# A change to a kernel

A Trainium2 kernel in Tile. Each change is traced through the code before it is run; then its result is given, and at the end why.

## The inputs

From the reference program:

~~~python
D_MODEL = 1024
BATCH = 1
SEQ = 512
DEPTH = 1
MEM_LEN = 256
EPS = 1e-6
SSD_HEADS = 16
SSD_HEAD_DIM = 64
SSD_WIDTH = SSD_HEADS * SSD_HEAD_DIM
SSD_GROUPS = 4
SSD_STATE = 128
CONV_WIDTH = 4
SSD_CHUNK = 128
CONV_CH = SSD_WIDTH + 2 * SSD_GROUPS * SSD_STATE
DA_HEADS = 8
DA_HEAD_DIM = 64
DA_V_DIM = 2 * DA_HEAD_DIM
DA_WIDTH = DA_HEADS * DA_V_DIM
Q_BLOCK = 128
NUM_BUCKETS = 32
MAX_DISTANCE = 128
IN_SIZES = (SSD_WIDTH, CONV_CH, SSD_HEADS, DA_WIDTH, DA_WIDTH, DA_WIDTH)
IN_WIDTH = SSD_WIDTH + CONV_CH + SSD_HEADS + 3 * DA_WIDTH
MIX_WIDTH = SSD_WIDTH + DA_WIDTH
CROSS_HEADS = 4
CROSS_HEAD_DIM = D_MODEL // CROSS_HEADS
D_FF = 2816
N_ATTN_HEADS = 8
HEAD_DIM = 64
ATTN_WIDTH = N_ATTN_HEADS * HEAD_DIM
CONV_GROUPS = 8
CONV_WIDTH_2 = 512
CONV_K = 3
D_FF_2 = 4 * D_MODEL
PLE_DIM = 256
SPLIT_SIZES = (ATTN_WIDTH, ATTN_WIDTH, ATTN_WIDTH, CONV_WIDTH_2, CONV_WIDTH_2, CONV_WIDTH_2, D_MODEL, D_MODEL)
D_IN = sum(SPLIT_SIZES)
_drawn_inputs = setup_inputs
def setup_inputs(seed=0):
    out = dict(first_inputs(seed))
    for name, value in second_inputs(seed + 1).items():
        if name != "x":
            out[name + "_2"] = value
    return out
def setup_inputs(seed=0):
    import zlib
    import numpy as np
    out = dict(_drawn_inputs(seed))
    spreads = {}
    factors = {'norm_ffn1_w': 3.701,
     'conv_b': 5.553,
     'd_skip': 5.176,
     'ssd_norm_w': 3.892,
     'subln_w': 4.89,
     'norm_cross_w': 8.0,
     'norm_mem_w': 8.0,
     'norm_ffn2_w': 6.735,
     'g_ple_2': 23.659}
    for name, (base, spread) in spreads.items():
        noise = np.random.default_rng([zlib.crc32(name.encode()), seed]).standard_normal(out[name].shape)
        drawn = base * np.exp(spread * noise) if base else spread * noise
        out[name] = __import__('jax').numpy.asarray(drawn.astype(out[name].dtype))
    for name, factor in factors.items():
        out[name] = (out[name] * factor).astype(out[name].dtype)
    return out
~~~

## The kernel

This version passes the check below. Parts that the changes do not touch are left out, as marked.

~~~python
import math
from contextlib import ExitStack
import numpy as np
import concourse.bass as bass
from concourse import mybir
F32 = mybir.dt.float32
F32R = mybir.dt.float32r
AF = mybir.ActivationFunctionType
ALU = mybir.AluOpType
AX = mybir.AxisListType
PSUM = bass.MemoryType.PSUM
DRAM = bass.MemoryType.DRAM
P = 128
T = 512
D = 1024
KD = 8
MEM = 256
# ... lines 18 to 50 left out
def constants():
# ... lines 52 to 56 left out
    ones = np.ones((P, P), np.float32)
# ... lines 58 to 60 left out
    oh = np.zeros((33, 640), np.float32)
    b = bucket(n)
    ok = n >= 0
    oh[b[ok], j[ok]] = 1.0
# ... lines 65 to 67 left out
class Stream:
    def __init__(self, k, dram):
        self.k = k
        self.dram = dram
        self.spec = []
        self.chunk = -1
        self.used = CHUNK
        self.raw = None
        self.loaded = 0
        self.ahead = []
# ... lines 78 to 82 left out
    def take(self, name, k0, nk, c0, nc_):
# ... lines 84 to 95 left out
        hi = k.wp.tile([P, HALF], F32R, tag="whi", bufs=k.WB, name=k.nm("whi"))
        lo = k.wp.tile([P, HALF], F32R, tag="wlo", bufs=k.WB, name=k.nm("wlo"))
        nc.scalar.copy(out=hi[:, :n], in_=s)
# ... lines 99 to 102 left out
    def pack(self, inputs, nchunks):
        out = np.zeros((nchunks, P, CHUNK), np.float32)
        for ch, off, name, k0, nk, c0, nc_ in self.spec:
            if isinstance(name, tuple):
                name, cols = name
            else:
                cols = range(c0, c0 + nc_)
            a = inputs[name]
            a = a.reshape(a.shape[-2], a.shape[-1])
            blk = a[k0 * P:(k0 + nk) * P, list(cols)].reshape(nk, P, nc_)
            out[ch, :, off:off + nk * nc_] = blk.transpose(1, 0, 2).reshape(P, nk * nc_)
        return out
class Chain:
# ... lines 116 to 121 stand in the diff
        self.ah = [k.t(k.ap_, T, f"{tags[0]}{i}", dt=F32R)[:, :n] for i in range(KD)]
        self.al = [k.t(k.ap_, T, f"{tags[1]}{i}", dt=F32R)[:, :n] for i in range(KD)]
        self.at = [None] * KD
        self.sq = SumSq(k, n) if stats else None
        self.rst = self.rsb = None
        self.rsb_at = None
    def tile(self, m, x, lag=3.0):
        k = self.k
        k.split_scaled(x, self.gain(m), self.ah[m], self.al[m])
        if self.sq:
            self.sq.add(x)
        self.at[m] = k.clk + lag
        if m == KD - 1 and self.sq:
            k.spawn(self.chain(), lag)
    def first(self, x):
        k = self.k
        for i in range(KD):
            k.split_scaled(x[i], self.gain(i), self.ah[i], self.al[i])
            self.at[i] = 0.9 * i
        def squares():
            for i in range(KD):
                self.sq.add(x[i])
            k.nc.vector.tensor_copy(out=k.ident_r, in_=k.ident)
            yield 14.0
            yield from self.chain()
        k.spawn(squares(), 1.0)
    def ready(self, i):
        return self.at[i] is not None and self.at[i] <= self.k.clk
    def chain(self):
        k = self.k
        nt = self.n // P
        ps = self.sq.colsum()
        r = k.rs_tok(ps, nt, D)
        yield 2.2
        rsb = k.bcast_tok(r, nt)
        self.rst = r
        self.rsb = rsb
    def have(self):
        return self.rsb is not None
class SumSq:
# ... lines 162 to 183 stand in the diff
    ACCB = 4
    MISCB = 4
    def __init__(self, tc, I, O, dbg=None):
        self.tc, self.nc, self.I, self.O = tc, tc.nc, I, O
        self.cnt = 0
        self.dbg = dbg or {}
        self.clk = 0.0
        self.chains = []
    def nm(self, s):
        self.cnt += 1
        return f"{s}_{self.cnt}"
    def spawn(self, gen, delay=0.0):
        c = Chain(gen, self.clk + delay)
        self.chains.append(c)
        return c
    def step(self, ch):
        try:
            ch.ready = self.clk + next(ch.gen)
        except StopIteration:
            ch.done = True
            self.chains.remove(ch)
    def drive(self, main):
        while True:
            ch = next((c for c in self.chains if c.ready <= self.clk), None)
# ... lines 208 to 217 left out
        while self.chains:
            ch = min(self.chains, key=lambda c: c.ready)
            self.clk = max(self.clk, ch.ready)
            self.step(ch)
    def until(self, cond):
        while not cond():
            yield IDLE
    def d(self, label, base):
        return base + DELAY.get(label, 0.0)
    def drain(self, chains):
        yield from self.until(lambda: all(c.done for c in chains))
    def mm(self, out, lhsT, rhs, start, stop):
        ins = self.nc.tensor.matmul(out, lhsT=lhsT, rhs=rhs, start=start, stop=stop,
                                    skip_group_check=True)
        self.pin(ins)
        n = 1
        for s in rhs.shape[1:]:
            n *= s
        self.clk += max(n, P) / 2400.0 * (4 if rhs.dtype == F32 else 1)
# ... lines 237 to 241 left out
    def acc(self):
        return self.pp.tile([P, T], F32, tag="acc", bufs=self.ACCB, name=self.nm("acc"))
    def misc(self):
        return self.pp.tile([P, T], F32, tag="misc", bufs=self.MISCB, name=self.nm("misc"))
    def t(self, pool, n, tag, bufs=None, dt=F32):
        shape = [P] + (list(n) if isinstance(n, (list, tuple)) else [n])
        kw = {} if bufs is None else dict(bufs=bufs)
        return pool.tile(shape, dt, tag=tag, name=self.nm(tag), **kw)
    def col(self, name, j=0):
        c = COL0[name] + j
        return self.cols[:, c:c + 1]
    def gain(self, name):
        return lambda m: self.col(name, m)
# ... lines 255 to 257 left out
    def stt(self, out, in0, scalar, in1, op0, op1):
        self.nc.vector.scalar_tensor_tensor(out=out, in0=in0, scalar=scalar, in1=in1,
                                            op0=op0, op1=op1)
    def tt(self, out, in0, in1, op):
        self.nc.vector.tensor_tensor(out=out, in0=in0, in1=in1, op=op)
    def split(self, src, hi, lo):
        self.nc.scalar.copy(out=hi, in_=src)
        self.tt(lo, src, hi.bitcast(F32), ALU.subtract)
    def split_scaled(self, src, scale, hi, lo):
        self.nc.scalar.activation(out=hi, in_=src, func=AF.Copy, scale=scale)
        self.stt(lo, src, scale, hi.bitcast(F32), ALU.mult, ALU.subtract)
    def mm3(self, ps, sh, sl, mh, ml, first, last):
        self.mm(ps, sh, mh, first, False)
        self.mm(ps, sh, ml, False, False)
        self.mm(ps, sl, mh, False, last)
    def lins(self, items, G=2):
        open_, full, idx = [], [], 0
        while open_ or full or idx < len(items):
            if full and ("pre" not in full[0] or full[0]["pre"]()):
                o = full.pop(0)
                o["evac"](o["ps"])
                continue
            go = next((o for o in open_ if o["ready"](o["k"])), None)
            if go is None:
                if idx < len(items) and len(open_) < G and len(open_) + len(full) < self.ACCB:
                    o = dict(items[idx])
# ... lines 284 to 290 stand in the diff
                    yield IDLE
                continue
            k = go["k"]
            wh, wl = go["w"]
            self.mm3(go["ps"], wh[:, k], wl[:, k], go["ah"][k], go["al"][k], k == 0,
                     k == go["nk"] - 1)
            go["k"] += 1
            if go["k"] == go["nk"]:
# ... lines 299 to 304 stand in the diff
    def lin_n(self, name, c0, ah, al, nt, evac):
        wide = isinstance(name, tuple)
        slabs = []
        for k0, nk in ((0, 3), (3, 3), (6, 2)) if wide else ((0, 4), (4, 4)):
            w = self.W.take(name, k0, nk, c0, 272 if wide else 256)
            slabs += [(w[0][:, k], w[1][:, k]) for k in range(nk)]
        per = 1 if wide else 2
        for c in range(nt):
            if c % per == 0:
                ps = self.acc()
            o = ps[:, :272] if wide else ps[:, (c % 2) * 256:(c % 2) * 256 + 256]
            for k in range(KD):
                wh, wl = slabs[k]
                self.mm3(o, ah[k][:, c * P:(c + 1) * P], al[k][:, c * P:(c + 1) * P],
                         wh, wl, k == 0, k == KD - 1)
                if k % 2:
                    yield
            if wide:
                evac(o, c)
            elif c % 2 == 1 or c == nt - 1:
                for cc in range(c - c % 2, c + 1):
                    evac(ps[:, (cc % 2) * 256:(cc % 2) * 256 + 256], cc)
    def rsqrt(self, out, in_, n):
        self.nc.gpsimd.tensor_tensor(out=out, in0=in_, in1=self.mhalf[:, :n], op=ALU.pow)
    def rs_tok(self, ps, nt, width, tag="rst"):
        v = self.t(self.sp, 4, "rsv", 2)
        self.nc.vector.tensor_scalar(out=v[:, :nt], in0=ps, scalar1=1.0 / width, scalar2=EPS,
                                     op0=ALU.mult, op1=ALU.add)
# ... lines 333 to 339 stand in the diff
        self.tt(rl[:, :nt], r[:, :nt], rh[:, :nt].bitcast(F32), ALU.subtract)
        ps = self.misc()
        for c in range(nt):
# ... lines 343 to 349 stand in the diff
        if name in self.dbg:
            for k, t in enumerate(tiles):
                self.nc.sync.dma_start(out=self.dbg[name][k * P:(k + 1) * P, :], in_=t)
    def build(self):
        tc, nc, I = self.tc, self.nc, self.I
        with ExitStack() as es:
            self.pp = es.enter_context(tc.tile_pool(name="pp", bufs=1, space=PSUM))
            self.cp = es.enter_context(tc.tile_pool(name="cp", bufs=1))
            self.sp = es.enter_context(tc.tile_pool(name="sp", bufs=1))
            self.xp = es.enter_context(tc.tile_pool(name="xp", bufs=1))
            self.ap_ = es.enter_context(tc.tile_pool(name="ap", bufs=1))
            self.wp = es.enter_context(tc.tile_pool(name="wp", bufs=1))
            self.dp = es.enter_context(tc.tile_pool(name="dp", bufs=1, space=DRAM))
            self.W = Stream(self, I["w"])
            self.drive(self.main())
    def main(self):
        nc, I = self.nc, self.I
        self.cols = self.cp.tile([P, NCOLS], F32, name="cols")
        nc.scalar.dma_start(out=self.cols, in_=I["cols"])
# ... lines 369 to 376 left out
        self.ident, self.tri, self.low, self.strict, self.ones = (mats[:, i] for i in range(5))
# ... lines 378 to 380 left out
        nx = Norm(self, self.gain("norm_ffn1_w"))
        nx.first(x)
        with self.tc.tile_pool(name="bt", bufs=1) as bp:
# ... lines 384 to 394 left out
    def residual(self, nxt, scale=None, last=True):
        x = self.x
        def make(m):
            def evac(ps):
                if scale is None:
                    self.tt(x[m], ps, x[m], ALU.add)
                else:
                    self.stt(x[m], ps, scale, x[m], ALU.mult, ALU.add)
                if nxt is not None:
                    nxt.tile(m, x[m])
            return evac
        return make
    def ffn(self, nx, w_in, w_out, make_next):
        tc, nc = self.tc, self.nc
        with tc.tile_pool(name=self.nm("ff"), bufs=1) as fp:
            f0 = 0
            for nf in (8, 8, 6):
                hh, hl, ht = [None] * nf, [None] * nf, [None] * nf
                items = []
                def gate(i, st):
                    def evac(ps):
                        g = self.t(fp, T, "g", 2)
                        self.tt(g, ps, nx.rsb, ALU.mult)
                        nc.scalar.activation(out=g, in_=g, func=AF.Silu)
                        st["g"] = g
                    return evac
                def up(i, st):
                    def evac(ps):
                        u = self.t(fp, T, "u", 2)
                        self.tt(u, ps, nx.rsb, ALU.mult)
                        self.tt(u, u, st["g"], ALU.mult)
                        hh[i], hl[i] = self.t(fp, T, "hh", 12, F32R), self.t(fp, T, "hl", 12, F32R)
                        self.split(u, hh[i], hl[i])
                        ht[i] = self.clk + 3.5
                    return evac
                for i in range(nf):
                    st = {}
# ... lines 432 to 439 left out
                yield from self.lins([
                    self.item(w_out, m * P, hh, hl, mk(m), k0=f0, nk=nf,
                              ready=lambda k: ht[k] <= self.clk) for m in range(KD)])
                f0 += nf
    def mixer(self):
        tc, nc, x, I = self.tc, self.nc, self.x, self.I
        nx = self.nx
        with ExitStack() as es:
            mp = es.enter_context(tc.tile_pool(name="mx", bufs=1))
# ... lines 449 to 451 left out
            with tc.tile_pool(name="y32", bufs=1) as yp:
# ... lines 453 to 457 left out
                        def evac(ps, c, blk=blk):
                            nc.scalar.activation(out=v[:, c, blk * 256:blk * 256 + 256], in_=ps,
                                                 func=AF.Copy, scale=nx.rst[:, c:c + 1])
                        yield from self.lin_n("w_in_mix", 5136 + blk * 256, nx.ah, nx.al, 4, evac)
                    yield from self.drain(chains)
                self.yp = es.enter_context(tc.tile_pool(name="yhl", bufs=1, side="right"))
# ... lines 464 to 488 left out
        nc, I = self.nc, self.I
        oh = bp.tile([33, 640], F32, name="oh")
        nc.scalar.dma_start(out=oh, in_=I["oh"])
        rb = bp.tile([33, 8], F32, name="rb")
# ... lines 493 to 506 left out
        tc, nc, I = self.tc, self.nc, self.I
        mm = self.mm
        ah, al = nx.ah, nx.al
# ... lines 510 to 517 left out
        have = {}
# ... lines 519 to 554 left out
            def evac(ps):
                u = self.t(sp, T + 4, "u", 2)
                nc.gpsimd.memset(u[:, 0:4], 0.0)
                self.tt(u[:, 4:], ps, nx.rsb, ALU.mult)
                c = out
                nc.scalar.activation(out=c, in_=u[:, 4:], func=AF.Identity,
                                     scale=self.col("conv_w", 48 + j), bias=self.col("conv_b", j))
                for i in range(3):
                    self.stt(c, u[:, 1 + i:1 + i + T], self.col("conv_w", 16 * i + j), c,
                             ALU.mult, ALU.add)
# ... lines 565 to 672 left out
            def evac(ps, c):
                nc.scalar.activation(out=zs[:, c], in_=ps[:, :256], func=AF.Copy,
                                     scale=nx.rst[:, c:c + 1])
                if g == 0:
                    nc.scalar.activation(out=raw[:, c], in_=ps[:, 256:], func=AF.Copy,
                                         scale=nx.rst[:, c:c + 1])
# ... lines 679 to 692 left out
    def diff(self, ap, nx, v):
# ... lines 694 to 705 left out
        def block(h, i, qs, ks, kl, bt, po, r0, on, done):
# ... lines 707 to 709 left out
            for c in range(2):
# ... lines 711 to 720 left out
                nc.scalar.activation(out=lg[:, c], in_=lg[:, c], func=AF.Exp,
                                     bias=mx[:, c:c + 1], accum_out=sm[:, c:c + 1])
# ... lines 723 to 741 left out
            for i in range(4):
                nc.scalar.activation(out=on[:, i], in_=po[:, i * P:(i + 1) * P], func=AF.Square,
                                     scale=r0[:, i:i + 1], accum_out=yss[:, i:i + 1])
            rv, rr = self.t(ap, 4, "rv", 2), self.t(ap, 4, "rr", 2)
# ... lines 746 to 749 left out
            for i in range(4):
                nc.scalar.activation(out=on[:, i], in_=po[:, i * P:(i + 1) * P], func=AF.Copy,
                                     scale=rr[:, i:i + 1])
# ... lines 753 to 759 left out
        for h in range(8):
            st = {}
# ... lines 762 to 783 left out
    def stack_q(self, pool, q):
        nc = self.nc
        qs = [self.t(pool, T, f"qs{c}", 2, F32R) for c in range(2)]
        a, b = slice(0, 64), slice(64, 128)
        for s, me, ot in ((qs[0], a, b), (qs[1], b, a)):
            nc.scalar.copy(out=s[me], in_=q[me])
            self.tt(s[ot], q[me], s[me].bitcast(F32), ALU.subtract)
        return qs
    def stack_k(self, pool, k):
        nc = self.nc
        ks = [self.t(pool, T, f"ks{c}", 2, F32R) for c in range(2)]
        kl = self.t(pool, T, "kl", 2, F32R)
        a, b = slice(0, 64), slice(64, 128)
        for s, me, ot in ((ks[0], a, b), (ks[1], b, a)):
            nc.scalar.copy(out=s[me], in_=k[me])
            nc.gpsimd.tensor_copy(out=s[ot], in_=s[me])
            self.tt(kl[me], k[me], s[me].bitcast(F32), ALU.subtract)
        return ks, kl
    def cross(self):
        tc, nc, x, I = self.tc, self.nc, self.x, self.I
        with ExitStack() as es:
            cp = es.enter_context(tc.tile_pool(name="ca", bufs=1))
# ... lines 806 to 833 stand in the diff
        yield from self.lins([self.item("w_ck", m * P, mh, ml, key(m), n=MEM,
                                        pre=lambda: "b" in st) for m in range(KD)])
        for blk in range(4):
            def evac(ps, c, blk=blk):
                s_ = slice(blk * 256, blk * 256 + 256)
                self.split_scaled(ps, st["r"][:, c:c + 1], vh[:, c, s_], vl[:, c, s_])
            yield from self.lin_n("w_cv", blk * 256, mh, ml, 2, evac)
    def cross2(self, cp, kh, kl, vh, vl):
        nc, x = self.nc, self.x
        nx = self.nx
        oh, ol, ot = [None] * KD, [None] * KD, [None] * KD
        def block(h, i, qh, ql, pt, done):
            s_ = slice(i * P, (i + 1) * P)
            ps = self.misc()
            for j in range(2):
                self.mm3(ps[:, :MEM], qh[j][:, s_], ql[j][:, s_], kh[2 * h + j], kl[2 * h + j],
                         j == 0, j == 1)
            mx, sm = self.t(cp, 1, "mx", 4), self.t(cp, 1, "sm", 4)
            nc.vector.tensor_reduce(out=mx, in_=ps[:, :MEM], axis=AX.X, op=ALU.max, negate=True)
            p = self.t(cp, MEM, "p", 4)
            nc.scalar.activation(out=p, in_=ps[:, :MEM], func=AF.Exp, bias=mx, accum_out=sm)
# ... lines 855 to 861 left out
            done.append(i)
            if len(done) < 4:
                return
            ph, pl = [], []
            for b in range(2):
                a, l = self.t(cp, T, "ph", 2, F32R), self.t(cp, T, "pl", 2, F32R)
                self.split(pt[b], a, l)
                ph.append(a)
                pl.append(l)
            yield self.d("y12", 2.2)
            for e in range(2):
                ps = self.misc()
                s_ = slice(h * 256 + e * P, h * 256 + e * P + P)
                for b in range(2):
                    self.mm3(ps, vh[:, b, s_], vl[:, b, s_], ph[b], pl[b], b == 0, b == 1)
                t_ = 2 * h + e
                oh[t_], ol[t_] = self.t(cp, T, f"oh{t_}", dt=F32R), self.t(cp, T, f"ol{t_}", dt=F32R)
# ... lines 879 to 884 stand in the diff
            ql = [self.t(cp, T, "ql", 4, F32R) for _ in range(2)]
            def query(j):
                def evac(ps):
                    q32 = self.t(cp, T, "q32", 2)
                    self.stt(q32, ps, 1.0 / 16, nx.rsb, ALU.mult, ALU.mult)
# ... lines 890 to 896 stand in the diff
        self.nx = Norm(self, self.gain("norm_ffn2_w"))
        mk = self.residual(self.nx)
        yield from self.lins([
            self.item("w_co", m * P, oh, ol, mk(m),
                      ready=lambda k: ot[k] is not None and ot[k] <= self.clk)
            for m in range(KD)], G=self.WB - 1)
        yield from self.drain(chains)
    def block2(self):
# ... lines 905 to 918 stand in the diff
                    def evac(ps):
                        g = self.t(mp, T, "ga", 4)
                        self.tt(g, ps, nx.rsb, ALU.mult)
                        sgs[m, j] = g
                    return evac
                return [self.item("w_in_2", 3072 + j * D + m * P, nx.ah, nx.al, gate(j))
                        for j in range(2)]
            with tc.tile_pool(name="st", bufs=1) as bp:
                chains = yield from self.stick(bp, nx, oh, ol, ot, ch, cl, ct)
                yield from self.lins(gates(0) + gates(1))
# ... lines 929 to 983 stand in the diff
            for k in range(2):
                nc.sync.dma_start(out=pe[k], in_=I["pT"][k * P:(k + 1) * P, :])
                self.split(pe[k], ph[k], pl[k])
            def ple(m):
# ... lines 988 to 1059 stand in the diff
        ah, al = nx.ah, nx.al
        nlow, nones = self.t(bp, P, "nlow", dt=F32R), self.t(bp, P, "nones", dt=F32R)
        for o, i in ((nlow, self.low), (nones, self.ones)):
            nc.vector.tensor_scalar(out=o, in0=i, scalar1=-1.0, scalar2=None, op0=ALU.mult)
        v = self.t(bp, [4, T], "v")
        nc.scalar.preload_act_table_set("natural_log_exp_and_others")
        def head(j, c, qs, ks, kl, po, done):
            hi = slice(c * 64, c * 64 + 64)
            L = {}
            Z = {}
            h = 2 * j + c
            def logits(b):
                n = T - P * b
                pz = Z[b] = self.misc()
                kb = slice(b * P, (b + 1) * P)
                mm(pz[:, :n], ks[c][:, kb], qs[c][:, b * P:], True, False)
                mm(pz[:, :n], kl[hi, kb], qs[c][hi, b * P:], False, False)
                e = self.t(bp, T, "e", 2)
                nc.scalar.activation(out=e[:, :n], in_=pz[:, :n], func=AF.Abs)
                nc.scalar.activation(out=e[:, :n], in_=e[:, :n], func=AF.Exp, scale=-1.0)
# ... lines 1080 to 1126 left out
        for j in range(4):
            st = {}
# ... lines 1129 to 1139 left out
            if j == 0:
                for blk in range(2):
                    def evac(ps, c, blk=blk):
                        nc.scalar.activation(out=v[:, c, blk * 256:blk * 256 + 256], in_=ps,
                                             func=AF.Copy, scale=nx.rst[:, c:c + 1])
# ... lines 1145 to 1153 left out
            def ecu(ps):
# ... lines 1155 to 1157 left out
                nc.scalar.activation(out=t1, in_=u[:, 2:], func=AF.Copy,
                                     scale=self.col("w_conv_2", 8 + j))
# ... lines 1160 to 1171 left out
    def __init__(self, k):
        self.k = k
        self.gg = k.t(k.sp, KD, "gg")
        c = lambda n: k.cols[:, COL0[n]:COL0[n] + KD]
        k.tt(self.gg, c("norm_final_w"), c("g_pre_mix_2"), ALU.mult)
        self.base = Norm(k, lambda m: self.gg[:, m:m + 1], stats=False)
        self.ah, self.al = self.base.ah, self.base.al
        self.s1 = SumSq(k)
        self.s2 = SumSq(k, scale=k.gain("norm_final_w"))
        self.rsb = self.rst = None
    def tile(self, m, x):
        self.base.tile(m, x)
        self.s1.add(x)
        self.s2.add(x)
        if m == KD - 1:
            self.k.spawn(self.chain(), 3.0)
    def ready(self, i):
        return self.base.ready(i)
    def have(self):
        return self.rsb is not None
# ... lines 1192 to 1196 left out
        r2 = k.t(k.sp, 4, "r2")
        k.tt(r2, p2, rf, ALU.mult)
        k.tt(r2, r2, rf, ALU.mult)
        r2 = k.rs_tok(r2, 4, D, "r2o")
        rr = k.t(k.sp, 4, "rr")
# ... lines 1202 to 1205 left out
        self.rst, self.rsb = rr, k.bcast_tok(rr, 4)
# ... lines 1207 to 1222 left out
SHAPES = {"xT": (D, T), "memT": (D, MEM), "pT": (256, T), "w": (NCHUNKS, P, CHUNK),
# ... lines 1224 to 1230 left out
    I = {n: nc.dram_tensor(n, s, F32, kind="ExternalInput").ap() for n, s in SHAPES.items()}
    O = {"outT": nc.dram_tensor("outT", (D, T), F32, kind="ExternalOutput").ap()}
# ... lines 1233 to 1239 left out
~~~

## The check

Each version is built for the chip and then run in the instruction-level simulator with its race detector on. The run must end, and the outputs must be finite and agree with the reference within bounds. A version can fail by a data race, a semaphore race, a deadlock, NaN or inf, wrong values, a read of memory that it has not written, or a refusal by the build. The simulator fills memory that was never written with NaN and refuses most reads of bytes that still belong to an earlier tile. Tile gives a tile its slot at its first write; tiles of one tag take their slots in the order in which the code first writes them, while other ready work may be reordered; a deadlock over slots is found when the kernel is built. The race detector takes semaphore waits and drains, with what follows from them, as order. Queue order serves between TensorE's matmuls and transposes, except in the row-tile case below; on another engine it does not order a compute instruction's write after an earlier compute instruction's read, whatever the distance. It also counts as data races, when nothing orders them, two engines on one PSUM bank and 32-partition quadrant, reads included; two matmuls from different row tiles of one tiling mode into one bank and quadrant; and two Pool instructions in which different Q7 cores both read or both write the same 16 partitions, the cores being counted from each operand's start partition. A wait on an engine's compute instruction covers its earlier compute instructions. Most reads of SBUF or PSUM bytes last written under another tensor's name are refused, padding included.

## Change 1, to the kernel above

~~~diff
--- before.py
+++ after.py
@@ -116,6 +116,13 @@
     def __init__(self, gen, ready):
         self.gen, self.ready, self.done = gen, ready, False
 IDLE = "idle"
+def bind(f, h):
+    return lambda *a: f(*a, h=h)
+class Sl:
+    def __init__(self, tiles, sl):
+        self.tiles, self.sl = tiles, sl
+    def __getitem__(self, k):
+        return self.tiles[k][:, self.sl]
 class Norm:
     def __init__(self, k, gain, tags=("ah", "al"), n=T, stats=True):
         self.k, self.gain, self.n = k, gain, n
@@ -162,22 +169,53 @@
     def __init__(self, k, n=T, scale=None):
         self.k, self.n, self.scale, self.i = k, n, scale, 0
         self.acc = k.t(k.sp, T, "ss", 2)
-    def add(self, x):
-        k, n = self.k, self.n
-        sc = 1.0 if self.scale is None else self.scale(self.i)
-        q = self.acc if self.i == 0 else k.t(k.sp, T, "sq", 1)
-        k.nc.scalar.activation(out=q[:, :n], in_=x, func=AF.Square, scale=sc)
-        if self.i:
-            k.tt(self.acc[:, :n], self.acc[:, :n], q[:, :n], ALU.add)
-        self.i += 1
-    def colsum(self):
+    def add(self, x, i=None, sl=None):
         k = self.k
-        nt = self.n // P
+        if i is None:
+            i, self.i = self.i, self.i + 1
+        sl = sl or slice(0, self.n)
+        sc = 1.0 if self.scale is None else self.scale(i)
+        q = self.acc[:, sl] if i == 0 else k.t(k.sp, T, "sq", 1)[:, sl]
+        k.nc.scalar.activation(out=q, in_=x, func=AF.Square, scale=sc)
+        if i:
+            k.tt(self.acc[:, sl], self.acc[:, sl], q, ALU.add)
+    def colsum(self, c0=0, nt=None):
+        k = self.k
+        nt = nt or self.n // P
         ps = k.misc()
         for c in range(nt):
-            k.mm(ps[:, c:c + 1], lhsT=self.acc[:, c * P:(c + 1) * P], rhs=k.ones[:, 0:1],
-                 start=True, stop=True)
+            k.mm(ps[:, c:c + 1], lhsT=self.acc[:, (c0 + c) * P:(c0 + c + 1) * P],
+                 rhs=k.ones[:, 0:1], start=True, stop=True)
         return ps[:, :nt]
+HT = T // 2
+HS = (slice(0, HT), slice(HT, T))
+class HalfNorm:
+    def __init__(self, k, gain):
+        self.k, self.gain = k, gain
+        self.ah = [k.t(k.ap_, T, f"ah{i}", dt=F32R) for i in range(KD)]
+        self.al = [k.t(k.ap_, T, f"al{i}", dt=F32R) for i in range(KD)]
+        self.at = [[None] * KD for _ in range(2)]
+        self.sq = SumSq(k)
+        self.rst, self.rsb = [None] * 2, [None] * 2
+    def tile(self, m, h, x, lag):
+        k = self.k
+        k.split_scaled(x, self.gain(m), self.ah[m][:, HS[h]], self.al[m][:, HS[h]])
+        self.at[h][m] = k.clk + lag
+    def squares(self, h, x):
+        k = self.k
+        for m in range(KD):
+            self.sq.add(x[m][:, HS[h]], m, HS[h])
+        yield k.d("hn1", 3.0)
+        ps = self.sq.colsum(2 * h, 2)
+        r = k.rs_tok(ps, 2, D, f"rst{h}")
+        yield k.d("hn2", 2.2)
+        self.rsb[h] = k.bcast_tok(r, 2, f"rsb{h}", k.hp)
+        self.rst[h] = r
+    def ready(self, i, h=None):
+        t = [self.at[h][i]] if h is not None else [self.at[0][i], self.at[1][i]]
+        return all(a is not None and a <= self.k.clk for a in t)
+    def have(self, h=None):
+        return all(self.rsb[g] is not None for g in ((h,) if h is not None else (0, 1)))
 class K:
     RAWB = 3
     WB = 4
@@ -284,7 +322,13 @@
                     idx += 1
                     n = o.get("n", T)
                     o["ps"] = self.acc()[:, :n]
-                    o["w"] = self.W.take(o["name"], o["k0"], o["nk"], o["c0"], P)
+                    share = o.get("share")
+                    if share is None or "w" not in share:
+                        o["w"] = self.W.take(o["name"], o["k0"], o["nk"], o["c0"], P)
+                        if share is not None:
+                            share["w"] = o["w"]
+                    else:
+                        o["w"] = share["w"]
                     o["k"] = 0
                     open_.append(o)
                 else:
@@ -299,6 +343,19 @@
                 open_.remove(go)
                 full.append(go)
             yield
+    def halves(self, ms, make):
+        out = []
+        its = [make(m) for m in ms]
+        for it in its:
+            it["share"] = {}
+        for h in range(2):
+            for it in its:
+                o = dict(it, n=HT, ah=Sl(it["ah"], HS[h]), al=Sl(it["al"], HS[h]))
+                for key in ("ready", "pre", "evac"):
+                    if key in it:
+                        o[key] = bind(it[key], h)
+                out.append(o)
+        return out
     def item(self, name, c0, ah, al, evac, ready=None, k0=0, nk=KD, **kw):
         return dict(name=name, c0=c0, k0=k0, nk=nk, ah=ah, al=al, evac=evac,
                     ready=ready or (lambda k: True), **kw)
@@ -333,7 +390,7 @@
         r = self.t(self.sp, 4, tag, 2)
         self.rsqrt(r[:, :nt], v[:, :nt], nt)
         return r
-    def bcast_tok(self, r, nt, tag="rsb"):
+    def bcast_tok(self, r, nt, tag="rsb", pool=None):
         n = nt * P
         rh, rl = self.t(self.sp, 4, "rh", 2, F32R), self.t(self.sp, 4, "rl", 2, F32R)
         self.nc.vector.tensor_copy(out=rh[:, :nt], in_=r[:, :nt])
@@ -343,7 +400,7 @@
             o = ps[:, c * P:(c + 1) * P]
             self.mm(o, rh[:, c:c + 1].to_broadcast([P, P]), self.ident_r, True, False)
             self.mm(o, rl[:, c:c + 1].to_broadcast([P, P]), self.ident_r, False, True)
-        o = self.t(self.sp, T, tag, 2)
+        o = self.t(pool, n, tag, 2) if pool else self.t(self.sp, T, tag, 2)
         self.nc.scalar.copy(out=o[:, :n], in_=ps[:, :n])
         return o[:, :n]
     def dump(self, name, tiles):
@@ -806,28 +863,26 @@
             kh = [self.t(cp, MEM, f"kh{m}", dt=F32R) for m in range(KD)]
             kl = [self.t(cp, MEM, f"kl{m}", dt=F32R) for m in range(KD)]
             vh, vl = self.t(cp, [2, D], "vh", dt=F32R), self.t(cp, [2, D], "vl", dt=F32R)
-            with tc.tile_pool(name="cm", bufs=1) as mp:
-                yield from self.memory(mp, kh, kl, vh, vl)
-            yield from self.cross2(es.enter_context(tc.tile_pool(name="cq", bufs=1)), kh, kl, vh, vl)
-    def memory(self, cp, kh, kl, vh, vl):
+            cq = es.enter_context(tc.tile_pool(name="cq", bufs=1))
+            yield from self.cross2(cq, kh, kl, vh, vl)
+    def memory(self, cp, mem, kh, kl, vh, vl):
         tc, nc, I = self.tc, self.nc, self.I
-        mh = [self.t(cp, MEM, f"mh{k}", dt=F32R) for k in range(KD)]
-        ml = [self.t(cp, MEM, f"ml{k}", dt=F32R) for k in range(KD)]
+        mh = [self.t(cp, MEM, f"oh{k}", dt=F32R) for k in range(KD)]
+        ml = [self.t(cp, MEM, f"ol{k}", dt=F32R) for k in range(KD)]
         sq = SumSq(self, MEM)
+        st = {}
         for k in range(KD):
-            m_ = self.t(cp, MEM, "mem", KD)
-            nc.sync.dma_start(out=m_, in_=I["memT"][k * P:(k + 1) * P, :])
+            m_ = mem[k // 2][:, k % 2]
             self.split_scaled(m_, self.col("norm_mem_w", k), mh[k], ml[k])
             sq.add(m_)
-        st = {}
         def stats():
             st["r"] = self.rs_tok(sq.colsum(), 2, D, "mst")
             yield 2.2
             st["b"] = self.bcast_tok(st["r"], 2)
-        self.spawn(stats())
+        self.spawn(stats(), self.d("mem", 4.0))
         def key(m):
             def evac(ps):
-                k32 = self.t(cp, MEM, "k32", 2)
+                k32 = self.t(cp, MEM, "q32", 2)
                 self.tt(k32, ps, st["b"], ALU.mult)
                 self.split(k32, kh[m], kl[m])
             return evac
@@ -879,6 +934,12 @@
                 self.split(ps, oh[t_], ol[t_])
                 ot[t_] = self.clk + 2.0
                 yield self.d("y13", 0.2)
+        mem = []
+        for k in range(0, KD, 2):
+            m_ = self.t(cp, [2, MEM], ("ph", "pl")[k // 4], 2)
+            nc.sync.dma_start(out=m_, in_=self.I["memT"][k * P:(k + 2) * P, :].rearrange(
+                "(c p) n -> p c n", p=P))
+            mem.append(m_)
         chains = []
         for h in range(4):
             qh = [self.t(cp, T, "qh", 4, F32R) for _ in range(2)]
@@ -890,7 +951,9 @@
                     self.split(q32, qh[j], ql[j])
                 return evac
             yield from self.lins([self.item("w_cq", (2 * h + j) * P, nx.ah, nx.al, query(j),
-                                            nx.ready, pre=nx.have) for j in range(2)])
+                                            nx.ready, pre=nx.have) for j in range(2)], G=3)
+            if h == 0:
+                yield from self.memory(cp, mem, kh, kl, vh, vl)
             pt, done = [], []
             for i in range(4):
                 chains.append(self.spawn(block(h, i, qh, ql, pt, done), self.d(f"ca{i}", 2.5 + 0.8 * i)))
@@ -905,14 +968,14 @@
         tc, nc, x, I = self.tc, self.nc, self.x, self.I
         nx = self.nx
         with ExitStack() as es:
-            op = es.enter_context(tc.tile_pool(name="b2o", bufs=1))
+            op = es.enter_context(tc.tile_pool(name="b2o", bufs=1, side="right"))
             oh = [self.t(op, T, f"oh{k}", dt=F32R) for k in range(4)]
             ol = [self.t(op, T, f"ol{k}", dt=F32R) for k in range(4)]
             ch = [self.t(op, T, f"ch{k}", dt=F32R) for k in range(4)]
             cl = [self.t(op, T, f"cl{k}", dt=F32R) for k in range(4)]
             ot = [None] * 4
             ct = [None] * 4
-            mp = es.enter_context(tc.tile_pool(name="gp", bufs=1))
+            mp = es.enter_context(tc.tile_pool(name="gp", bufs=1, side="right"))
             sgs = {}
             def gates(m):
                 def gate(j):
@@ -929,55 +992,31 @@
                 yield from self.drain(chains)
             self.dump("oh", [t.bitcast(F32) for t in oh])
             self.dump("ch", [t.bitcast(F32) for t in ch])
-            with tc.tile_pool(name="mix", bufs=1) as bp:
-                mh = [self.t(bp, T, f"mh{k}", dt=F32R) for k in range(KD)]
-                ml = [self.t(bp, T, f"ml{k}", dt=F32R) for k in range(KD)]
-                mt = [None] * KD
-                def tail(m):
-                    g0, g1 = sgs[m, 0], sgs[m, 1]
-                    def ea(ps):
-                        for j, g in enumerate((g0, g1)):
-                            nc.scalar.activation(out=g, in_=g, func=AF.Sigmoid,
-                                                 bias=self.col("b_gate_2", 8 * j + m))
-                        self.tt(g0, ps, g0, ALU.mult)
-                    def ec(ps):
-                        self.tt(g1, ps, g1, ALU.mult)
-                        self.tt(g0, g0, g1, ALU.add)
-                        self.split(g0, mh[m], ml[m])
-                        mt[m] = self.clk + 4.0
-                    return [self.item("w_attn_out_2", m * P, oh, ol, ea, nk=4),
-                            self.item("w_conv_out_2", m * P, ch, cl, ec, nk=4)]
-                for m in range(KD):
-                    if (m, 0) not in sgs:
-                        yield from self.lins(gates(m))
-                    yield from self.lins(tail(m))
-                mo = [self.t(bp, T, f"mo{m}") for m in range(KD)]
-                sq = SumSq(self)
-                def evac(m):
-                    def f(ps):
-                        nc.vector.tensor_copy(out=mo[m], in_=ps)
-                        sq.add(ps)
-                    return f
-                yield from self.lins([
-                    self.item("w_o_2", m * P, mh, ml, evac(m),
-                              ready=lambda k: mt[k] is not None and mt[k] <= self.clk)
-                    for m in range(KD)])
-                self.nx = nx = Norm(self, self.gain("g_pre_mlp_2"), stats=False)
-                nx.sq = SumSq(self)
-                def post():
-                    r = self.rs_tok(sq.colsum(), 4, D)
-                    yield self.d("y14", 2.2)
-                    rb = self.bcast_tok(r, 4)
-                    for m in range(KD):
-                        self.stt(mo[m], mo[m], self.col("g_post_mix_2", m), rb, ALU.mult, ALU.mult)
-                        self.tt(x[m], x[m], mo[m], ALU.add)
-                        nx.tile(m, x[m], lag=3.5 + 2.0 * m)
-                self.spawn(post(), self.d("post1", 1.6))
-                pl_ = es.enter_context(tc.tile_pool(name="ple", bufs=1)) if 0 else None
-                yield from self.until(lambda: nx.at[KD - 1] is not None)
-        self.dump("x5", x)
-        with ExitStack() as es:
-            pl_ = es.enter_context(tc.tile_pool(name="ple", bufs=1))
+            bp = self.mixp = tc.tile_pool(name="mix", bufs=1)
+            bp = bp.__enter__()
+            mh = [self.t(bp, T, f"mh{k}", dt=F32R) for k in range(KD)]
+            ml = [self.t(bp, T, f"ml{k}", dt=F32R) for k in range(KD)]
+            mt = [None] * KD
+            def tail(m):
+                g0, g1 = sgs[m, 0], sgs[m, 1]
+                def ea(ps):
+                    for j, g in enumerate((g0, g1)):
+                        nc.scalar.activation(out=g, in_=g, func=AF.Sigmoid,
+                                             bias=self.col("b_gate_2", 8 * j + m))
+                    self.tt(g0, ps, g0, ALU.mult)
+                def ec(ps):
+                    self.tt(g1, ps, g1, ALU.mult)
+                    self.tt(g0, g0, g1, ALU.add)
+                    self.split(g0, mh[m], ml[m])
+                    mt[m] = self.clk + 4.0
+                return [self.item("w_attn_out_2", m * P, oh, ol, ea, nk=4),
+                        self.item("w_conv_out_2", m * P, ch, cl, ec, nk=4)]
+            for m in range(KD):
+                if (m, 0) not in sgs:
+                    yield from self.lins(gates(m))
+                yield from self.lins(tail(m))
+        with tc.tile_pool(name="ple", bufs=1, side="right") as pl_:
+            self.hp = pl_
             ph = [self.t(pl_, T, f"ph{k}", dt=F32R) for k in range(2)]
             pl = [self.t(pl_, T, f"pl{k}", dt=F32R) for k in range(2)]
             pe = [self.t(pl_, T, f"pe{m}") for m in range(KD)]
@@ -988,72 +1027,123 @@
                 def evac(ps):
                     nc.scalar.copy(out=pe[m], in_=ps)
                 return self.item("w_ple_proj_2", m * P, ph, pl, evac, nk=2)
+            mo = [self.t(bp, T, f"mo{m}") for m in range(KD)]
+            sq = SumSq(self)
+            nx = HalfNorm(self, self.gain("g_pre_mlp_2"))
+            def post(h):
+                yield self.d("post1", 1.6)
+                r = self.rs_tok(sq.colsum(2 * h, 2), 2, D, f"rst{h}")
+                yield self.d("post2", 2.2)
+                rb = self.bcast_tok(r, 2, f"rsb{h}", pl_)
+                hs = HS[h]
+                for m in range(KD):
+                    self.stt(mo[m][:, hs], mo[m][:, hs], self.col("g_post_mix_2", m), rb,
+                             ALU.mult, ALU.mult)
+                    self.tt(x[m][:, hs], x[m][:, hs], mo[m][:, hs], ALU.add)
+                    nx.tile(m, h, x[m][:, hs], 2.6 + 1.2 * m)
+                yield self.d("post3", 6.0)
+                yield from nx.squares(h, x)
+            def out(m):
+                def evac(ps, h=None):
+                    hs = slice(0, T) if h is None else HS[h]
+                    nc.vector.tensor_copy(out=mo[m][:, hs], in_=ps)
+                    sq.add(ps, m, hs)
+                    if m == KD - 1:
+                        self.spawn(post(h))
+                return self.item("w_o_2", m * P, mh, ml, evac,
+                                 ready=lambda k, h=None: mt[k] is not None and mt[k] <= self.clk)
+            yield from self.lins([out(m) for m in range(4)])
+            yield from self.lins(self.halves(range(4, KD), out))
+            yield from self.until(lambda: nx.at[0][KD - 1] is not None)
             yield from self.mlp(nx, ple)
             self.dump("x6", x)
             nx = self.nx
             with tc.tile_pool(name="fin", bufs=1) as bp:
                 def fin(m):
-                    def evac(ps):
-                        o = self.t(bp, T, "o", 3)
-                        self.tt(o, ps, nx.rsb, ALU.mult)
-                        nc.scalar.activation(out=o, in_=o, func=AF.Sigmoid)
-                        self.tt(o, o, pe[m], ALU.mult)
-                        self.tt(o, o, x[m], ALU.add)
-                        nc.sync.dma_start(out=self.O["outT"][m * P:(m + 1) * P, :], in_=o)
-                    return evac
-                yield from self.lins([self.item("w_ple_gate_2", m * P, nx.ah, nx.al, fin(m), nx.ready,
-                                                pre=nx.have) for m in range(KD)], G=self.WB - 1)
+                    def evac(ps, h=None):
+                        for g in ((0, 1) if h is None else (h,)):
+                            hs = HS[g]
+                            o = self.t(bp, HT, "o", 6)
+                            self.tt(o, ps[:, hs] if h is None else ps, nx.rsb[g], ALU.mult)
+                            nc.scalar.activation(out=o, in_=o, func=AF.Sigmoid)
+                            self.tt(o, o, pe[m][:, hs], ALU.mult)
+                            self.tt(o, o, x[m][:, hs], ALU.add)
+                            nc.sync.dma_start(out=self.O["outT"][m * P:(m + 1) * P, hs], in_=o)
+                    return self.item("w_ple_gate_2", m * P, nx.ah, nx.al, evac, nx.ready, pre=nx.have)
+                yield from self.lins([ple(m) for m in range(KD)])
+                yield from self.lins(self.halves(range(3), fin), G=3)
+                yield from self.lins([fin(m) for m in range(3, KD)])
     def mlp(self, nx, ple):
         tc, nc, x = self.tc, self.nc, self.x
-        with tc.tile_pool(name="mlp", bufs=1) as bp:
-            yield from self.lins([ple(m) for m in range(4)])
-            F = [self.t(bp, T, f"F{m}") for m in range(KD)]
+        with tc.tile_pool(name="mlp", bufs=1, side="right") as bp:
+            F = [None] * KD
             for part in range(4):
                 hh, hl, ht = [None] * 8, [None] * 8, [None] * 8
                 def up(i):
-                    def evac(ps):
-                        t_ = self.t(bp, T, "t", 2)
+                    def evac(ps, h=None):
+                        n = T if h is None else HT
+                        hs = slice(0, T) if h is None else HS[h]
+                        t_ = self.t(bp, T, "t", 2)[:, :n]
                         nc.scalar.activation(out=t_, in_=ps, func=AF.Relu)
                         self.stt(t_, ps, 0.0, t_, ALU.max, ALU.mult)
-                        hh[i], hl[i] = self.t(bp, T, "hh", 12, F32R), self.t(bp, T, "hl", 12, F32R)
-                        self.split(t_, hh[i], hl[i])
-                        ht[i] = self.clk + 3.5
-                    return evac
-                yield from self.lins([self.item("w_up_2", (part * 8 + i) * P, nx.ah, nx.al, up(i), nx.ready)
-                                      for i in range(8)], G=self.WB - 1)
+                        if not h:
+                            hh[i], hl[i] = self.t(bp, T, "hh", 12, F32R), self.t(bp, T, "hl", 12, F32R)
+                        self.split(t_, hh[i][:, hs], hl[i][:, hs])
+                        if h != 0:
+                            ht[i] = self.clk + 3.5
+                    return self.item("w_up_2", (part * 8 + i) * P, nx.ah, nx.al, evac, nx.ready)
+                if part == 0:
+                    yield from self.lins(self.halves(range(4), up), G=4)
+                    self.mixp.__exit__(None, None, None)
+                    bp2 = self.mlp2 = tc.tile_pool(name="mlpF", bufs=1)
+                    bp2 = bp2.__enter__()
+                    F[:] = [self.t(bp2, T, f"F{m}") for m in range(KD)]
+                    yield from self.lins([up(i) for i in range(4, 8)])
+                else:
+                    yield from self.lins([up(i) for i in range(8)])
                 if part == 3:
                     sq = SumSq(self)
+                    nn = self.nx = HalfNorm(self, self.gain("g_ple_2"))
+                def post(h):
+                    yield self.d("post4", 2.2)
+                    ps = sq.colsum(2 * h, 2)
+                    q, r2 = self.t(bp, 2, f"q{h}"), self.t(bp, 2, f"r2{h}")
+                    rs = nx.rst[h][:, :2]
+                    self.tt(r2, rs, rs, ALU.mult)
+                    self.tt(q, ps, r2, ALU.mult)
+                    self.tt(q, q, r2, ALU.mult)
+                    rr = self.rs_tok(q, 2, D, f"rst{h}")
+                    self.tt(rr[:, :2], rr[:, :2], r2, ALU.mult)
+                    yield self.d("post5", 2.6)
+                    rb = self.bcast_tok(rr, 2, f"rsb{h}", self.hp)
+                    hs = HS[h]
+                    for m in range(KD):
+                        self.stt(F[m][:, hs], F[m][:, hs], self.col("g_post_mlp_2", m), rb,
+                                 ALU.mult, ALU.mult)
+                        self.tt(x[m][:, hs], x[m][:, hs], F[m][:, hs], ALU.add)
+                        nn.tile(m, h, x[m][:, hs], 2.6 + 1.2 * m)
+                    yield self.d("post6", 2.0)
+                    yield from nn.squares(h, x)
                 def down(m):
-                    def evac(ps):
+                    def evac(ps, h=None):
+                        hs = slice(0, T) if h is None else HS[h]
                         if part == 0:
                             nc.scalar.copy(out=F[m], in_=ps)
                         else:
-                            self.tt(F[m], ps, F[m], ALU.add)
+                            self.tt(F[m][:, hs], ps, F[m][:, hs], ALU.add)
                         if part == 3:
-                            sq.add(F[m])
-                    return evac
-                yield from self.lins([self.item("w_down_2", m * P, hh, hl, down(m), k0=part * 8,
-                                                ready=lambda k: ht[k] <= self.clk) for m in range(KD)])
-            yield from self.until(lambda: nx.rst is not None)
-            rs = nx.rst
-            self.nx = nn = Norm(self, self.gain("g_ple_2"))
-            def post():
-                ps = sq.colsum()
-                q, r2 = self.t(bp, 4, "q"), self.t(bp, 4, "r2")
-                self.tt(r2, rs, rs, ALU.mult)
-                self.tt(q, ps, r2, ALU.mult)
-                self.tt(q, q, r2, ALU.mult)
-                rr = self.rs_tok(q, 4, D, "rst2")
-                self.tt(rr, rr, r2, ALU.mult)
-                yield self.d("y15", 2.6)
-                rb = self.bcast_tok(rr, 4)
-                for m in range(KD):
-                    self.stt(F[m], F[m], self.col("g_post_mlp_2", m), rb, ALU.mult, ALU.mult)
-                    self.tt(x[m], x[m], F[m], ALU.add)
-                    nn.tile(m, x[m], lag=3.5 + 2.0 * m)
-            self.spawn(post(), self.d("post2", 2.2))
-            yield from self.lins([ple(m) for m in range(4, KD)])
-            yield from self.until(lambda: nn.at[KD - 1] is not None)
+                            sq.add(F[m][:, hs], m, hs)
+                            if m == KD - 1:
+                                self.spawn(post(h))
+                    return self.item("w_down_2", m * P, hh, hl, evac, k0=part * 8,
+                                     ready=lambda k, h=None: ht[k] <= self.clk)
+                if part < 3:
+                    yield from self.lins([down(m) for m in range(KD)])
+                else:
+                    yield from self.lins([down(m) for m in range(4)])
+                    yield from self.lins(self.halves(range(4, KD), down))
+            yield from self.until(lambda: nn.at[1][KD - 1] is not None)
+            self.mlp2.__exit__(None, None, None)
     def stick(self, bp, nx, oh, ol, ot, ch, cl, ct):
         nc = self.nc
         mm = self.mm
~~~

### Trace

1. Hunks in order.
 - `bind`, `Sl`: closures and half-column views.
 - `SumSq.add/colsum`: column slices; tags `ss` (2) and `sq` (1) in `sp`.
 - `HalfNorm`: tags `ah0..7`, `al0..7` in `ap_`, `rst0/1` in `sp`, `rsb0/1` in `self.hp`.
 - `lins`: shared weights; `halves`: eight half items from four.
 - `bcast_tok`: optional pool, `n` columns.
 - `cross`/`memory`: pool `cm` removed; tags `oh/ol/q32/ph/pl` reused in `cq`.
 - `block2`: `b2o`, `gp` move to the right side; `mix` is entered by hand.
 - `ple`: right side, opened while `mix` is open; `out` and `post` by halves.
 - `mlp`: right side; `mix` closed inside part 0; `mlpF` opened on the left.
 - `fin`: `ple` matmuls moved here; half outputs.

2. Shared weights. Does a later take recycle a slot before h=1 reads it? `halves(range(4), up)` lists h=0 for i=0..3, then h=1. The four first items take four `whi/wlo` pairs, with `WB = 4`; items 5 to 8 use `share["w"]`. The next take comes after `lins` has issued all eight, and its first write waits on those reads. `down` and `out` also hold four, `fin` three. Each matrix slice still enters the stream once. This closes.

3. Closures. `ready` becomes `f(k, h=h)`, `pre` becomes `have(h=h)`, `evac` becomes `evac(ps, h=h)`; each callee accepts `h`. In `up`, h=0 allocates `hh[i]` by `if not h`, h=1 writes columns 256..511, and `ht[i]` is set for h=1 or None. `down` starts after `lins` has drained `full`, so `ht[k]` is a number. Both halves are written before the first read.

4. Sums of squares. For `sq` in `out`, m=0 writes all of `acc` through i == 0; m=1..3 add 512 columns; m=4..7 add halves. `post(0)` is spawned at m=7, h=0 and reads `colsum(0, 2)`, columns 0..255, complete by then. `post(1)` reads 256..511. `squares` writes each half of its own `acc` at m=0. `ss` has two slots, first-written in the order mix sum, nx sum, part-3 sum, nn sum; each older one has had its `colsum` issued. Closed.

5. Small tags. `rst0` is written as the mix statistic, `nx.rst[0]`, part 3's `rr`, then `nn.rst[0]`. The fourth needs `nx.rst[0]`'s slot, whose reader `self.tt(r2, rs, rs, ALU.mult)` is issued earlier. `rsb0` follows the same rotation; `nx.rsb` is never read, so it releases after its write. No cycle.

6. Cross attention. `mem` tiles are [2, 256], 2 KiB, two under `ph` and two under `pl`; the DMA writes them before `split_scaled` reads. `mh`, `ml` use tags `oh0..7`, `ol0..7`; the attention outputs with those tags are first written in `block`, after the key and value matmuls are issued. `lin_n` reads `st["r"]` after every key item passed `pre`, which needs `"b"`, set after `"r"`. Blocks of h=0 spawn after `memory` returns. Values hold.

7. End of `block2`. `fin` reads `pe[m]`, written by the `ple` items in the preceding `lins`. `nn.have` guards `nn.rsb[g]`. `mlp2.__exit__` follows `nn.at[1][7]`, by which point `post(1)`, and the earlier `post(0)`, have used `F`. The new VectorE forms have at most one PSUM tensor input, so operands are legal.

8. Lifetime of `mix`. `mo` is read by `post(1)`, and h=1 `up` items require `nx.at[1][k]`, so that loop is traced before `self.mixp.__exit__`. That ordering is sound, but it forces `mix`, `ple` and `mlp` to be open together: h=0 and h=1 `up` evacuations write `t`, `hh` and `hl` before `mix` closes. Do the three fit?

9. Space per partition at that point, 512 fp32 being 2048 B.
 - `mix`: 8 `mh` + 8 `ml` + 8 `mo` = 24 × 2048 = 49152.
 - `ple`: 2 `ph` + 2 `pl` + 8 `pe` = 24576, plus `rsb0/1` 4 × 1024 = 4096; together 28672.
 - `mlp`: `t` 2 × 2048 = 4096; `hh` and `hl` with 12 slots each = 49152; together 53248, small `q`/`r2` aside.
 - Sum: 131072 B = 128 KiB.

10. What stays open beneath.
 - `x`: 8 × 2048 = 16384.
 - `ap_`: 16 × 2048 = 32768.
 - `whi`, `wlo`: `wh[:, k]` runs to k=7 with 128 columns, so `HALF` is at least 1024; 2 × 4 × 4096 = 32768.
 - `sp`: `ss` 4096, `sq` 2048, `rsb` 4096 = 10240.
 - Sum: 92160 B = 90 KiB, without raw weight chunks and constants.
 The lines fixing `CHUNK` and the raw tile are left out; they only add.

11. Total: 131072 + 92160 = 223232 B = 218 KiB, before raw chunks. The Trainium skill's SBUF page gives 224 KiB active per partition and about 208 KiB usable after the descriptor scratch, 212992 B. The floor exceeds this by 10240 B. Three raw buffers of at least 1024 fp32 columns would add 12 KiB or more and pass 224 KiB too.

12. Did the old layout stay below? Its `mix` stage held `b2o` 32 + `gp` 8 + `mix` 48 = 88 KiB; its `mlp` stage held `ple` 24 + `mlp` 68 = 92 KiB. Over the same floor these are 178 and 182 KiB, leaving room for raw chunks and constants. The new stage adds 36 KiB over the larger of them. After `mix` closes the need is 28 + 52 + 16 = 96 KiB, near the old figure.

13. Could the overlap shrink? Only 4 `hh` and 4 `hl` tiles are written before `mix` closes; counting just those, `mlp` needs 20 KiB and the three pools 96 KiB. A tag, however, shares `bufs` slots, and both tags are declared with 12. On that reading the reservation is 52 KiB. How the allocator grows a pool is not visible, and this is the main doubt.

14. Forecast. Dataflow, weight sharing, tag rotation and chain ordering close in steps 2 to 8. The one fault is space: `mix`, `ple` and `mlp` open together over a floor of 90 KiB exceed the partition, independent of schedule, and the build meets it before any simulation. A refusal for lack of space is expected, with the slot-growth doubt left.

Verdict before the run: the build refuses it (chance of passing: 38 in 100).

### Result

The version was refused by the build.

~~~text
ValueError: Not enough space for pool "mlp" with 52.125 kb per partition, max_allocated=0 in MemoryType.SB. There was 25.34375 kb per partition left
  Pool allocated at kernel.py:1078
  line 1325, in kernel: k.build()
  line 412, in build: with ExitStack() as es:
~~~

## Trying a fix

Steps 8 to 11 and 14 found it: 52.125 kb is step 9's `mlp` with all 12 slots, 25.34375 kb the room left beside `mix` and `ple`. A repair must free 26.78125 kb; `mh` and `ml`, dead after the `out` products, hold 32.

~~~diff
--- before.py
+++ after.py
@@ -993,8 +993,10 @@
             self.dump("oh", [t.bitcast(F32) for t in oh])
             self.dump("ch", [t.bitcast(F32) for t in ch])
-            bp = self.mixp = tc.tile_pool(name="mix", bufs=1)
+            bp = self.mixp = tc.tile_pool(name="mo", bufs=1)
             bp = bp.__enter__()
-            mh = [self.t(bp, T, f"mh{k}", dt=F32R) for k in range(KD)]
-            ml = [self.t(bp, T, f"ml{k}", dt=F32R) for k in range(KD)]
+            mixs = ExitStack()
+            mixq = mixs.enter_context(tc.tile_pool(name="mix", bufs=1))
+            mh = [self.t(mixq, T, f"mh{k}", dt=F32R) for k in range(KD)]
+            ml = [self.t(mixq, T, f"ml{k}", dt=F32R) for k in range(KD)]
             mt = [None] * KD
             def tail(m):
@@ -1055,4 +1057,5 @@
             yield from self.lins([out(m) for m in range(4)])
             yield from self.lins(self.halves(range(4, KD), out))
+            mixs.close()
             yield from self.until(lambda: nx.at[0][KD - 1] is not None)
             yield from self.mlp(nx, ple)
~~~

With `mh` and `ml` closed before `mlp` opens, 57.34375 kb is free against 52.125, leaving 5.21875. The pool of `mo` lies beneath `mix` on the left, so both close in stack order, and `mlpF` later takes the 16 kb of `mo`. The earlier stages keep their totals. No matmul reads `mh` or `ml` after `out`. The remaining risk is a fault that the refusal hid, such as a chunk count altered by the new weight order or a slot deadlock. Chance of passing: 77 in 100.

The patched version passed the check.

The run confirms the space repair and shows no fault behind it; the patched version was not run on a chip. The patch cures the fault: `mh` and `ml` close before `mlp` opens, while the half-column overlap and all 12 slots stay. What it adds is an order: `mlp` tiles wait for the last reads of `mh` and `ml`. The chunk-count and slot-deadlock risks did not appear.

## Why change 1 failed

The rule that decides is the message's own: a pool must fit whole in the space left when it opens, with every tag counted at its declared slots. Before the change, the `with` block of `mix` ended before `ple` and `mlp` opened, so the three were never live together. Entering `mix` by hand and closing it inside part 0 removed that protection.

On a chip. The build refuses this version, so no program exists and nothing reaches a chip.

The trace in hindsight. The verdict was right. Steps 8 to 11 decided it: the sum of the three pools over the floor exceeds the usable space of the partition. Step 11's excess of 10240 bytes was a lower bound; the message's two figures put the true shortage at 26.78125 kb. Step 13's doubt, whether only the tiles written so far would count, is settled: the message's figure for `mlp` requires all 12 slots of both tags. The raw chunks and constants that steps 10 and 11 left out rest on lines not printed, and the verdict did not need them. The patched version shows that step 8's order does not require the whole of `mix` to stay open: only `mo` is still read while the up-projection runs.

To carry over. When a change keeps one pool open across the opening of another, add up all pools live at that moment, counting each tag at its full declared `bufs` times its largest tile rather than the tiles written so far.
